# A change to a kernel

A Trainium2 kernel in raw Bass. Each change is traced through the code before it is run; then its result is given, and at the end why.

## The inputs

From the reference program:

~~~python
D_MODEL = 1024
BATCH = 1
SEQ = 1024
DEPTH = 1
DEC_BATCH = 8
DEC_SEQ = 4
PAST_LEN = 8192
PAGE_SIZE = 128
BRANCH_WIDTH = D_MODEL // 2
N_BRANCHES = 3
CONV_A_WIDTH = 31
CONV_A_GROUPS = 8
SGU_CHUNK = 128
SGU_HEADS = 8
CONV_C_WIDTH = 3
N_GROUPS = 4
EXPERTS_PER_GROUP = 8
N_EXPERTS = N_GROUPS * EXPERTS_PER_GROUP
TOP_K = 2
D_FF_EXPERT = D_MODEL // 2
MOE_BLOCK = 128
IN_COLS = 7 * BRANCH_WIDTH + N_BRANCHES * D_MODEL
EPS = 1e-6
kernel_name = "hybrid_conv_sgu_shortconv_hmoe_step"
_drawn_inputs = setup_inputs
def setup_inputs(seed: int = 0) -> dict:
    key = jax.random.key(seed)
    k = jax.random.split(key, 30)
    L, D, W, E, F = DEPTH, D_MODEL, BRANCH_WIDTH, N_EXPERTS, D_FF_EXPERT
    f32 = jnp.float32
    def nrm(i, shape, s):
        return jax.random.normal(k[i], shape, f32) * s
    return {
        "x_prompt": nrm(0, (BATCH, SEQ, D), 1.0),
        "x_sample": nrm(1, (DEC_BATCH, DEC_SEQ, D), 1.0),
        "c_prompt": nrm(2, (BATCH, D), 1.0),
        "c_sample": nrm(3, (DEC_BATCH, D), 1.0),
        "state_conv_a": nrm(4, (L, DEC_BATCH, CONV_A_WIDTH - 1, W), 0.5),
        "state_conv_c": nrm(5, (L, DEC_BATCH, CONV_C_WIDTH - 1, W), 1.0),
        "norm1_g": 1.0 + nrm(6, (L, D), 0.02),
        "norm2_g": 1.0 + nrm(7, (L, D), 0.02),
        "w_ada": nrm(8, (L, D, 6 * D), 0.3 * D ** -0.5),
        "b_ada": nrm(9, (L, 6 * D), 0.02),
        "w_in": nrm(10, (L, D, IN_COLS), D ** -0.5),
        "a_dw_w": nrm(11, (L, CONV_A_WIDTH, W), CONV_A_WIDTH ** -0.5),
        "a_dw_b": nrm(12, (L, W), 0.02),
        "a_norm_g": 1.0 + nrm(13, (L, W), 0.02),
        "a_norm_b": nrm(14, (L, W), 0.02),
        "b_norm_g": 1.0 + nrm(15, (L, W), 0.02),
        "b_norm_b": nrm(16, (L, W), 0.02),
        "b_spatial_w": nrm(17, (L, SGU_HEADS, SGU_CHUNK, SGU_CHUNK), SGU_CHUNK ** -0.5),
        "b_spatial_b": 1.0 + nrm(18, (L, SGU_HEADS, SGU_CHUNK), 0.02),
        "c_conv_w": nrm(19, (L, CONV_C_WIDTH, W), CONV_C_WIDTH ** -0.5),
        "w_branch": nrm(20, (L, N_BRANCHES, W, D), W ** -0.5),
        "w_out": nrm(21, (L, D, D), D ** -0.5),
        "w_router_g": nrm(22, (L, D, N_GROUPS), D ** -0.5),
        "b_router_g": nrm(23, (L, N_GROUPS), 0.01),
        "w_router_e": nrm(24, (L, D, E), D ** -0.5),
        "b_router_e": nrm(25, (L, E), 0.01),
        "w1": nrm(26, (L, E, D, F), D ** -0.5),
        "w3": nrm(27, (L, E, D, F), D ** -0.5),
        "w2": nrm(28, (L, E, F, D), F ** -0.5),
        "final_norm_g": 1.0 + nrm(29, (D,), 0.02),
    }
def setup_inputs(seed=0):
    import zlib
    import numpy as np
    out = dict(_drawn_inputs(seed))
    spreads = {}
    factors = {'norm2_g': 6.913,
     'a_dw_b': 8.0,
     'a_norm_g': 8.0,
     'a_norm_b': 8.0,
     'b_norm_g': 2.907,
     'b_norm_b': 2.8,
     'b_spatial_b': 8.0,
     'b_router_g': 8.0,
     'b_router_e': 8.0,
     'final_norm_g': 2.92}
    for name, (base, spread) in spreads.items():
        noise = np.random.default_rng([zlib.crc32(name.encode()), seed]).standard_normal(out[name].shape)
        drawn = base * np.exp(spread * noise) if base else spread * noise
        out[name] = __import__('jax').numpy.asarray(drawn.astype(out[name].dtype))
    for name, factor in factors.items():
        out[name] = (out[name] * factor).astype(out[name].dtype)
    return out
~~~

## The kernel

This version passes the check below. Parts that the changes do not touch are left out, as marked.

~~~python
import numpy as np
import concourse.bass as bass
from concourse import mybir
from contextlib import ExitStack
F32 = mybir.dt.float32
F32R = mybir.dt.float32r
BF16 = mybir.dt.bfloat16
I32 = mybir.dt.int32
U32 = mybir.dt.uint32
ALU = mybir.AluOpType
ACT = mybir.ActivationFunctionType
AX = mybir.AxisListType
P = 128
D = 1024
KD = D // P
W = D // 2
CW = W // P
SEQ, NS, TS = 1024, 8, 4
SMP = NS * TS
HALF = SEQ // 2
PT = HALF // P
TOK = SEQ + SMP
NT = 2 * PT + 1
KA, KC = 31, 3
HA, HC = KA - 1, KC - 1
# ... lines 26 to 29 left out
EPS = 1e-6
NB_A, NB_C, NB_B = 0, 2, 1
# ... lines 32 to 40 left out
GC0 = B0 + 2 * CW
GB0 = GC0 + 2 * KD
# ... lines 43 to 46 left out
AS, CS = HA + TS, HC + TS
NPAR = KA + KC + 3 + NS * HC
PAR_B, PAR_G, PAR_S, PAR_H = KA + KC, KA + KC + 1, KA + KC + 2, KA + KC + 3
# ... lines 50 to 53 left out
def build(nc, x_prompt, x_sample, c_prompt, c_sample, state_conv_a, state_conv_c, norm1_g, norm2_g,
# ... lines 55 to 59 left out
    with ctx:
        def sem(name):
            return ctx.enter_context(nc.semaphore(name))
# ... lines 63 to 74 left out
        def sb(name, shape, dt=F32):
            t, top[0] = at(name, shape, dt, top[0])
            return t
        TG = [HALF, HALF + SMP]
        TM = TG[1]
# ... lines 80 to 92 left out
        h_hi = sb("h_hi", [P, KD, TM], F32R)
        h_lo = sb("h_lo", [P, KD, TM], F32R)
# ... lines 95 to 99 left out
        act1_hi = sb("act1_hi", [P, CW, TM], F32R)
        act1_lo = sb("act1_lo", [P, CW, TM], F32R)
# ... lines 102 to 104 left out
        v_tok = sb("v_tok", [P, PT + 1, W])
# ... lines 106 to 110 left out
        a_in = sb("a_in", [P, CW, HA + HALF + NS * AS])
        conv = sb("conv", [P, CW, TM])
        xs = sb("xs", [P, 2, D])
        sig = sb("sig", [P, TM])
        chb = sb("chb", [P, TM])
        vT = sb("vT", [P, TM])
        g_at = top[0]
        gq = sb("gq", [P, TM])
        gt = sb("gt", [P, TM])
        htmp, _ = at("htmp", [P, KD, P], F32, g_at)
        ot = [sb(f"ot{s}", [P, TM]) for s in range(2)]
        p_in = sb("p_in", [P, HC + HALF + NS * CS])
        cv = sb("cv", [P, TM])
# ... lines 124 to 129 stand in the diff
        bn_g = sb("bn_g", [P, W])
        bn_b = sb("bn_b", [P, W])
        parT = sb("parT", [P, CW, NPAR])
        n1T = sb("n1T", [P, KD])
        modT = sb("modT", [P, 3 * KD, 9])
        blk64 = sb("blk64", [P, P])
        blk2 = sb("blk2", [P, 2])
# ... lines 137 to 144 stand in the diff
        ny = sb("ny", [P, NT])
        nt_ = sb("nt_", [P, NT])
        r2y = sb("r2y", [P, NT])
        rw = sb("rw", [P, KD, NR])
        rb = sb("rb", [P, NR])
# ... lines 150 to 156 left out
        junk, _ = at("junk", [P, D], F32, act0_at)
# ... lines 158 to 167 left out
        hist, o = at("hist", [HA * TS, 2, W], F32, o)
# ... lines 169 to 190 left out
        yin, _ = at("yin", [P, 2, 2, D], F32, h_at)
# ... lines 192 to 241 left out
        z_free = [sem(f"z_free{s}") for s in range(2)]
        whi_ok, wlo_ok = sem("whi_ok"), sem("wlo_ok")
        item_mm = sem("item_mm")
        x_sq, x_n = sem("x_sq"), sem("x_n")
        hhi_ok, hlo_ok = sem("hhi_ok"), sem("hlo_ok")
        chi_ok, clo_ok = sem("chi_ok"), sem("clo_ok")
# ... lines 248 to 254 stand in the diff
        ot_ok = sem("ot_ok")
        xres_in = sem("xres_in")
        x1_sq = sem("x1_sq")
        ab_in = sem("ab_in")
        h2_ok, h2_out, x1_out = sem("h2_ok"), sem("h2_out"), sem("x1_out")
        st_out = sem("st_out")
        block = ctx.enter_context(nc.Block())
        H2 = TM // 2
        def zv(s, g):
            return z[s][:, 0, 0:HALF] if g == 0 else z[s][:, :, 0:H2]
        def tv(ap, g):
            return ap[:, 0:HALF] if g == 0 else ap[:, 0:TM].rearrange("p (b t) -> p b t", b=2)
        def chunk(t, i):
            return t[:, i, :] if isinstance(i, int) else \
                t[:, bass.ds(i, 1), :].rearrange("p o t -> p (o t)")
# ... lines 270 to 276 left out
        def seqs(ap):
            return ap.rearrange("p (n t) -> p n t", n=NS)
# ... lines 279 to 282 left out
        def slot_use(g, u):
            return NI // 2 * g + u
# ... lines 285 to 287 left out
        def use(s, *name):
            QFILL[name], QUSE[name] = (s, qn[s]), (s, qf[s])
            qn[s] += 1
            qf[s] += name[0] != "ada"
# ... lines 292 to 298 left out
        for t in range(PT):
            use(t % 2, "xT", 0, t)
        for g in range(2):
            if g:
                for i in range(PT):
                    use(0, "h2T", 0, i), use(1, "lg", 0, i)
            else:
                use_ada(range(4, 12))
            for i in range(CW):
                use(0, "vT", g, i)
            for t in range(PT + g):
# ... lines 310 to 321 stand in the diff
            use(0, "oT", g, 0), use(1, "oT", g, 1)
            if g == 0:
                use(0, "xT", 1, PT)
            for n in range(2, KD):
                use(n % 2, "oT", g, n)
        for i in range(PT + 1):
            use(0, "h2T", 1, i), use(1, "lg", 1, i)
        use(0, "rank"), use(1, "cnt"), use(1, "pos"), use(1, "list")
        def q_wait_free(pe, *name, more=0):
            s, n = QUSE[name]
            if n:
                pe.wait_ge(q_free[s], n + more)
            return s
        def q_wait_ready(eng, *name, more=0):
            s, n = QFILL[name]
            eng.wait_ge(q_ready[s], n + 1 + more)
            return s
        def q_wait_read(eng, *name, more=0):
            s, n = QUSE[name]
            eng.wait_ge(q_free[s], n + 1 + more)
# ... lines 342 to 345 left out
        def tiles(g):
            return [(t, P) for t in range(PT)] + ([(PT, SMP)] if g else [])
# ... lines 348 to 350 left out
        XT = [(g, t, rows) for g in range(2) for t, rows in tiles(g)]
        XN = {(g, t): n for n, (g, t, _) in enumerate(XT)}
        XUSE = {(g, t): sum(1 for gg, tt, _ in XT[:n] if tt % 2 == t % 2) for n, (g, t, _) in enumerate(XT)}
# ... lines 354 to 368 left out
        def dense_done(eng):
# ... lines 370 to 373 left out
            q_wait_read(eng, "lg", 1, PT)
# ... lines 375 to 660 left out
        def moe_vector(dve):
            def tt(out, a, b, op):
                return dve.tensor_tensor(out, a, b, op)
            def rsqrt(y, v, t):
                dve.drain()
                dve.tensor_scalar(y.bitcast(I32), v.bitcast(I32), 1, None, ALU.logical_shift_right)
                dve.drain()
                dve.tensor_scalar(y.bitcast(I32), y.bitcast(I32), -1, MAGIC, ALU.mult, ALU.add)
                for _ in range(3):
                    dve.drain()
                    tt(t, y, y, ALU.mult)
                    dve.drain()
                    dve.scalar_tensor_tensor(t, v, -0.5, t, ALU.mult, ALU.mult)
                    dve.drain()
                    last = dve.scalar_tensor_tensor(y, t, 1.5, y, ALU.add, ALU.mult)
                return last
# ... lines 677 to 827 left out
        def _(sp):
# ... lines 829 to 874 left out
        def _(pool):
            def x_load(g, t):
                s, rows = t % 2, dict(tiles(g))[t]
                if XUSE[g, t]:
                    gl, tl, _ = [k for k in XT if k[1] % 2 == s][XUSE[g, t] - 1]
                    q_wait_ready(pool, "xT", gl, tl)
                pool.dma_start(xs[0:rows, s, :], x_rows(g, t)).then_inc(x_in[s], 16)
# ... lines 882 to 898 left out
            pool.memset(a_in[:, :, 0:HA], 0.0).then_inc(consts, 1)
# ... lines 900 to 941 left out
            for j in range(12):
                pool.wait_ge(modr_ok, j + 1)
                pool.dma_start(mod_dram[:, j * 512:(j + 1) * 512], modr[:, j % 2, :]).then_inc(mod_out[j % 2], 16)
                if j == 3:
# ... lines 946 to 949 left out
                    for n in range(NS):
                        pool.dma_start(wsS[n * TS:(n + 1) * TS, :, n * TS:(n + 1) * TS],
                                       wsT[0:TS, :, 0:TS]).then_inc(bd_in, 16)
            def tail_out(g, t, rows):
                r0 = t * P + g * PT * P
                pool.dma_start(x1_dram[bass.ds(r0, rows), :], chunk(xres, t)[0:rows, :]).then_inc(x1_out, 16)
# ... lines 956 to 962 stand in the diff
                    pool.dma_start(new_a_sample[0, :, 0:HA - TS, :], state_conv_a[0, :, TS:HA, :]).then_inc(st_out, 16)
                    q_wait_read(pool, "stA")
                    q_wait_read(pool, "stC")
                    pool.dma_start(new_a_prompt[0, 0], xs[0:HA, 0, 0:W]).then_inc(st_out, 16)
                    pool.dma_start(new_c_prompt[0, 0], xs[0:HC, 1, 0:W]).then_inc(st_out, 16)
                    for n in range(NS):
                        pool.dma_start(new_a_sample[0, n, HA - TS:HA, :], xs[n * TS:(n + 1) * TS, 0, W:D]).then_inc(st_out, 16)
                        pool.dma_start(new_c_sample[0, n], xs[n * TS + TS - HC:(n + 1) * TS, 1, W:D]).then_inc(st_out, 16)
                    pool.wait_ge(v_out, 16)
                pool.wait_ge(blo_ok, CW * (g + 1))
                for t, rows in tiles(g):
# ... lines 974 to 982 left out
                q_wait_read(pool, "oT", g, KD - 1)
# ... lines 984 to 988 left out
            for off, buf in ((3, B2), (4, A2)):
                for n in range(NS):
                    pool.dma_start(buf[n * TS:(n + 1) * TS, :],
                                   mod_dram[1 + n:2 + n, off * D:(off + 1) * D].to_broadcast([TS, D])).then_inc(ab_in, 16)
# ... lines 993 to 995 left out
        def _(act):
            act.dma_start(crow[0:1, :], c_prompt).then_inc(c_in, 16)
            act.dma_start(crow[1:9, :], c_sample).then_inc(c_in, 16)
            def par(dst, src):
# ... lines 1000 to 1021 left out
            def x_square(g, t):
# ... lines 1023 to 1026 left out
                if n:
                    act.wait_ge(x_sq, n)
                act.activation(conv_flat[0:rows, 0:D], xs[0:rows, t % 2, :], ACT.Square,
                               accum_out=ssq[0:rows, n:n + 1]).then_inc(x_sq, 1)
            def h_round(g, t):
                rows = dict(tiles(g))[t]
                q_wait_read(act, "xT", g, t)
                if g and t == 0:
                    act.wait_ge(item_mm, item_no(0, O0 // 2, 0))
                act.activation(h_hi[:, :, t * P:t * P + rows], htmp[:, :, 0:rows], ACT.Copy).then_inc(hhi_ok, 1)
            def w_round(g, u, s, kn=KD):
                act.wait_ge(w_in_sem[s], slot_use(g, u) * 16 + 16)
# ... lines 1039 to 1043 left out
            s = q_wait_ready(act, "par")
            act.activation(parT[:], q[s][:, 0, 0:CW * 64].rearrange("p (c n) -> p c n", n=64)[:, :, 0:NPAR],
                           ACT.Copy).then_inc(q_free[s], 1)
            s = q_wait_ready(act, "n1")
            act.activation(n1T[:], q[s][:, 0, 0:KD], ACT.Copy).then_inc(q_free[s], 1)
            s = q_wait_ready(act, "hist")
# ... lines 1050 to 1054 left out
            s = q_wait_ready(act, "ws")
            act.activation(wsT[:], q[s][:, :, :].rearrange("p b (h t) -> p (b h) t", t=P), ACT.Copy).then_inc(q_free[s], 1)
            q_wait_read(act, "par")
            q_wait_read(act, "ws")
            act.activation(p_hist[:], parT[:, :, PAR_H:NPAR], ACT.Copy).then_inc(aux_ok, 1)
# ... lines 1060 to 1065 left out
            def tail_squares(g):
                q_wait_read(act, "oT", g, KD - 1)
                if g:
                    q_wait_read(act, "lg", 0, PT - 1)
# ... lines 1070 to 1074 left out
            def tail_tile(g, t, rows=P):
                s = q_wait_ready(act, "h2T", g, 0, more=t)
                act.activation(h2T[:, :, 0:rows], q[s][:, :, :].rearrange("p b (k t) -> p (b k) t", t=P)[:, :, 0:rows],
                               ACT.Copy).then_inc(q_free[s], 1)
            for g in range(2):
                T = TG[g]
                def a_chunk(i):
                    act.wait_ge(item_mm, item_no(g, i, 0) + 1)
                    if g or first(i):
                        act.wait_ge(z_free[1], slot_use(g, i))
                    act.activation(tv(sig, g), zv(0, g), ACT.Sigmoid).then_inc(z_free[0], 1)
# ... lines 1086 to 1094 left out
                def c_chunk(i, u, s0):
                    for k in range(3):
                        uk, s = u + (s0 + k) // 2, (s0 + k) % 2
                        if k == 0:
                            act.wait_ge(item_mm, item_no(g, uk, s) + 1)
                            act.activation(tv(chb, g), zv(s, g), ACT.Copy).then_inc(z_free[s], 1)
                        w_round(g, uk + 1, s)
                        if k == 2:
                            act.wait_ge(z_free[s], slot_use(g, uk) + 1)
                            act.activation(chunk(act0_hi, i)[:, 0:T], cv[:, 0:T], ACT.Copy).then_inc(chi_ok, 1)
                if g == 0:
                    q_wait_ready(act, "ada", 11)
# ... lines 1107 to 1111 left out
                def b_item(i, s):
# ... lines 1113 to 1115 left out
                    act.wait_ge(z_free[1 - s], slot_use(g, u) + s)
# ... lines 1117 to 1119 left out
                def b_chunk(i, kn=KD):
                    b_item(i, 0)
                    w_round(g, i + (B0 // 2 + 1), 0)
                    b_item(i, 1)
                    w_round(g, i + (B0 // 2 + 1), 1, kn)
                    s = q_wait_ready(act, "vT", g, 0, more=i)
                    if g:
                        act.activation(v_tok[0:SMP, PT, bass.ds(i * P, P)], q[s][0:SMP, 1, 0:P], ACT.Copy)
                    act.activation(v_tok[:, 0:PT, bass.ds(i * P, P)],
                                   q[s][:, 0, :].rearrange("p (t c) -> p t c", c=P), ACT.Copy).then_inc(q_free[s], 1)
# ... lines 1130 to 1134 left out
                def gate(n0, i, k0=KD, k1=CW):
                    u = i + n0 // 2
                    act.wait_ge(item_mm, item_no(g, u, 0) + 1)
                    act.wait_ge(z_free[1], slot_use(g, u))
                    act.activation(tv(sig, g), zv(0, g), ACT.Sigmoid).then_inc(z_free[0], 1)
                    if k0:
                        w_round(g, u + 1, 0, k0)
                        w_round(g, u + 1, 1, k1)
                with act.Fori(0, KD) as i:
                    gate(GC0, i)
                if g == 0:
                    for s in range(2):
                        act.wait_ge(mod_out[s], 16 * 6)
                else:
                    act.wait_ge(h2_out, 16 * PT)
                    q_wait_read(act, "lg", 0, PT - 1)
                act.wait_ge(bb_ok, PT + g * (PT + 1))
# ... lines 1152 to 1157 stand in the diff
                        act.activation(xs[0:SMP, k, W:D], q[s][0:SMP, 1, :], ACT.Copy).then_inc(q_free[s], 1)
                def squares(cs):
                    for c in cs:
                        q_wait_read(act, "mu", g, c)
                        act.activation(a_in[:, c, 0:T], conv[:, c, 0:T], ACT.Square).then_inc(asq_ok, 1)
                def silus(cs):
                    for c in cs:
                        n = CW * g + c
                        q_wait_read(act, "bc", g, c)
                        if n:
                            act.wait_ge(af_ok, n)
                        gain, shift = parT[:, c, PAR_G:PAR_G + 1], parT[:, c, PAR_S:PAR_S + 1]
                        act.activation(gq[:, 0:T], conv[:, c, 0:T], ACT.Sigmoid, bias=shift, scale=gain)
# ... lines 1171 to 1184 stand in the diff
                    act.wait_ge(alo_ok, CW)
                    x_square(1, 0)
                    x_square(1, 1)
                gate(GA0, KD - 1, None)
                def out_item(j, s, ready=None):
                    u = j + O0 // 2
                    act.wait_ge(item_mm, item_no(g, u, s) + 1)
                    if first(j) or g:
                        if isinstance(j, int):
                            q_wait_ready(act, "oT", g if j else 0, 2 * j - 2 + s if j else KD - 2 + s)
                        else:
                            q_wait_ready(act, "oT", g, 2 + s, more=j - 2)
# ... lines 1197 to 1201 left out
                    last.then_inc(ot_ok if g else z_free[s], 1)
# ... lines 1203 to 1228 left out
        def _(dve):
            def tt(out, a, b, op):
                return dve.tensor_tensor(out, a, b, op)
            def rsqrt(y, v, t):
                dve.drain()
                dve.tensor_scalar(y.bitcast(I32), v.bitcast(I32), 1, None, ALU.logical_shift_right)
                dve.drain()
                dve.tensor_scalar(y.bitcast(I32), y.bitcast(I32), -1, MAGIC, ALU.mult, ALU.add)
                for _ in range(3):
                    dve.drain()
                    tt(t, y, y, ALU.mult)
                    dve.drain()
                    dve.scalar_tensor_tensor(t, v, -0.5, t, ALU.mult, ALU.mult)
                    dve.drain()
                    last = dve.scalar_tensor_tensor(y, t, 1.5, y, ALU.add, ALU.mult)
                return last
            def w_low(g, u, s, kn=KD):
                dve.wait_ge(whi_ok, split_no(g, u, s) + 1)
                tt(w_lo[s][:, 0:kn, :], w_raw[s][:, 0:kn, :], w_hi[s][:, 0:kn, :].bitcast(F32),
                   ALU.subtract).then_inc(wlo_ok, 1)
            def x_norm(g, t):
                n, rows = XN[g, t], dict(tiles(g))[t]
                dve.wait_ge(x_sq, n + 1)
# ... lines 1252 to 1257 left out
            def x_mod(g, t):
                rows = dict(tiles(g))[t]
                dve.drain()
                s = q_wait_ready(dve, "xT", g, t)
# ... lines 1262 to 1278 left out
                tt(h_lo[:, :, t * P:t * P + rows], htmp[:, :, 0:rows],
                   h_hi[:, :, t * P:t * P + rows].bitcast(F32), ALU.subtract).then_inc(hlo_ok, 1)
# ... lines 1281 to 1315 left out
            def conv_taps(g, c, k, first_tap=False):
                src = chunk(a_in, c)
                wt = parT[:, c, k:k + 1] if isinstance(k, int) else parT[:, c, bass.ds(k, 1)]
                parts = [(conv[:, c, 0:HALF], src[:, bass.ds(k, HALF)])]
                if g:
                    parts.append((seqs(conv[:, c, HALF:TM]),
                                  src[:, HA + HALF:].rearrange("p (n t) -> p n t", t=AS)[:, :, bass.ds(k, TS)]))
                dve.drain()
                for out, x in parts:
                    if first_tap:
                        last = dve.tensor_scalar(out, x, wt, parT[:, c, PAR_B:PAR_B + 1], ALU.mult, ALU.add)
                    else:
                        last = dve.scalar_tensor_tensor(out, x, wt, out, ALU.mult, ALU.add)
                return last
# ... lines 1330 to 1338 left out
            def tail_logits(g, t, rows=P):
# ... lines 1340 to 1342 left out
                tt(dst, q[s][0:rows, 0, 0:NR], rb[0:rows, :], ALU.add).then_inc(q_free[s], 1)
            def tail_start(g):
                nt = PT + g
# ... lines 1346 to 1351 left out
            for g in range(2):
                T = TG[g]
                def a_chunk(i):
                    w_low(g, i + 1, 0)
                    s = 1
                    dve.wait_ge(z_free[0], slot_use(g, i) + 1)
# ... lines 1358 to 1363 left out
                    last.then_inc(z_free[1], 1)
# ... lines 1365 to 1370 left out
                if g == 0:
                    dve.wait_ge(consts, N_CONST)
                    q_wait_read(dve, "hist")
# ... lines 1374 to 1389 left out
                def c_chunk(i, u, s0, taps):
# ... lines 1391 to 1398 left out
                    dve.wait_ge(z_free[sh], slot_use(g, uh) + 1)
# ... lines 1400 to 1404 left out
                    last.then_inc(z_free[sc], 1)
# ... lines 1406 to 1411 left out
                    for k in range(KC):
                        dve.drain()
                        wt = parT[:, i, KA + k:KA + k + 1] if isinstance(i, int) else \
                            parT[:, bass.ds(i, 1), KA + k:KA + k + 1].rearrange("p a b -> p (a b)")
                        parts = [(cv[:, 0:HALF], p_in[:, k:k + HALF])]
# ... lines 1417 to 1419 left out
                        for out, x in parts:
                            if k == 0:
                                dve.tensor_scalar(out, x, wt, None, ALU.mult)
                            else:
                                dve.scalar_tensor_tensor(out, x, wt, out, ALU.mult, ALU.add)
                    for k in taps[len(taps) // 2:]:
                        conv_taps(g, 0, k)
                    dve.drain()
                    dve.wait_ge(item_mm, item_no(g, ub, sb_) + 1)
                    tt(tv(cv, g), zv(sb_, g), tv(cv, g), ALU.mult).then_inc(z_free[sb_], 1)
                    w_low(g, ub + 1, sb_)
                    n = i + CW * g
                    dve.wait_ge(chi_ok, n + 1)
                    tt(chunk(act0_lo, i)[:, 0:T], cv[:, 0:T], chunk(act0_hi, i)[:, 0:T].bitcast(F32),
                       ALU.subtract).then_inc(clo_ok, 1)
                conv_taps(g, 0, 0, True)
# ... lines 1436 to 1442 stand in the diff
                    dve.wait_ge(gq_ok, n + 1)
                    dve.tensor_scalar(gt[:, 0:T], gq[:, 0:T], GELU1, GELU0, ALU.mult, ALU.add)
                    dve.drain()
                    tt(tv(gt, g), tv(gt, g), zv(s, g), ALU.mult).then_inc(gt_ok, 1)
                    dst = vT
                    if s == 0:
                        if first(i):
                            q_wait_ready(dve, "vT", g, 0, more=i - 1)
                        out = tv(vT, g)
                    else:
                        out = tv(chunk(u_sb, i), g)
                    dve.wait_ge(gs_ok, n + 1)
                    tt(out, tv(gq, g), zv(s, g), ALU.mult).then_inc(z_free[s], 1)
# ... lines 1456 to 1474 stand in the diff
                        w_low(g, u + 1, 0, k0)
                    dve.wait_ge(z_free[0], slot_use(g, u) + 1)
                    dve.wait_ge(item_mm, item_no(g, u, 1) + 1)
                    m = chunk(macc, i)
                    if b == NB_C:
                        tt(tv(m, g), zv(1, g), tv(sig, g), ALU.mult).then_inc(z_free[1], 1)
                    else:
                        tt(tv(chb, g), zv(1, g), tv(sig, g), ALU.mult).then_inc(z_free[1], 1)
                        dve.drain()
                        last = tt(m[:, 0:T], m[:, 0:T], chb[:, 0:T], ALU.add)
                        if b == NB_A:
# ... lines 1486 to 1505 stand in the diff
                    src = q[s][:, 0, 0:CW * rows].rearrange("p (c t) -> p c t", t=rows)
                    ut = u_sb[:, :, t * P:t * P + rows]
                    dve.drain()
                    if rows == P:
                        tt(tmp, src, s_bias[:], ALU.add).then_inc(q_free[s], 1)
                    else:
                        for c in range(CW):
                            last = tt(seqs(tmp[:, c, :]), seqs(src[:, c, :]),
                                      s_bias[:, c:c + 1, 0:TS].to_broadcast([P, NS, TS]), ALU.add)
# ... lines 1515 to 1535 stand in the diff
                if g:
                    spatial(PT, SMP)
                for c in range(CW):
                    dve.wait_ge(bhi_ok, CW * g + c + 1)
                    tt(act1_lo[:, c, 0:T], u_sb[:, c, 0:T], act1_hi[:, c, 0:T].bitcast(F32), ALU.subtract).then_inc(blo_ok, 1)
                def parts_of(c, s):
                    p = [(conv[:, c, 0:HALF], q[s][:, 0, :])]
                    return p + [(conv[:, c, HALF:TM], q[s][:, 1, 0:SMP])] if g else p
                def centre(cs):
                    for c in cs:
                        s = q_wait_ready(dve, "mu", g, c)
                        for x, m in parts_of(c, s):
                            last = tt(x, x, m, ALU.subtract)
# ... lines 1549 to 1555 stand in the diff
                        last = dve.tensor_scalar(rs_v[0:rows, cc, t, :], src[0:rows, cc, t, :], EPS, None, ALU.add)
                    last.then_inc(q_free[s], 1)
                    a, b, c = (x[:, cc, :, :].rearrange("p c t j -> p (c t j)") for x in (rs_y, rs_v, rs_t))
                    rsqrt(a, b, c).then_inc(rs_ok, 1)
                def normed(c):
                    s = q_wait_ready(dve, "bc", g, c)
# ... lines 1562 to 1564 left out
                def silus(cs):
                    normed(cs[0])
                    for c in cs:
                        n = CW * g + c
                        if c + 1 in cs:
                            normed(c + 1)
                        dve.wait_ge(ay_ok, n + 1)
# ... lines 1572 to 1594 stand in the diff
                    x_norm(1, 0)
                    x_norm(1, 1)
                gated(NB_A, GA0, KD - 1, None)
                def out_smp(j, s):
                    if not g:
# ... lines 1600 to 1603 left out
                    tt(seqs(ot[s][:, HALF:TM]), seqs(zsample(s)), g1.unsqueeze(2).to_broadcast([P, NS, TS]),
                       ALU.mult).then_inc(z_free[s], 1)
                def out_add(j, s):
                    if isinstance(j, int):
                        q_wait_ready(dve, "oT", g, 2 * j + s)
                    else:
                        q_wait_ready(dve, "oT", g, 2 + s, more=j - 1)
# ... lines 1611 to 1615 left out
                    tt(x, q[s][:, 0, :].rearrange("p (t c) -> p t c", c=P), x, ALU.add).then_inc(q_free[s], 1)
# ... lines 1617 to 1656 left out
        def _(pe):
# ... lines 1658 to 1666 left out
            s = q_wait_free(pe, "hist")
# ... lines 1668 to 1672 left out
            s = q_wait_free(pe, "ws")
# ... lines 1674 to 1676 left out
            s = q_wait_free(pe, "sic")
# ... lines 1678 to 1681 left out
            q_wait_read(pe, "sic")
# ... lines 1683 to 1706 left out
            def item(g, u, s, hi, lo, kn=KD):
                pe.wait_ge(wlo_ok, split_no(g, u, s) + 1)
                if g or first(u):
                    pe.wait_ge(z_free[s], slot_use(g, u))
                for b, t0, t1 in halves(g):
                    for k in range(kn):
                        out = z[s][:, b, 0:t1 - t0]
                        pe.matmul(out, w_hi[s][:, k, :], hi[:, k, t0:t1], start=(k == 0), stop=False)
                        pe.matmul(out, w_hi[s][:, k, :], lo[:, k, t0:t1], start=False, stop=False)
                        last = pe.matmul(out, w_lo[s][:, k, :], hi[:, k, t0:t1], start=False, stop=(k == kn - 1))
                last.then_inc(item_mm, 1)
# ... lines 1718 to 1724 left out
            def logits(g, t, rows=P):
                q_wait_read(pe, "h2T", g, 0, more=t)
# ... lines 1727 to 1731 left out
            for g in range(2):
                T = TG[g]
                pe.wait_ge(hlo_ok, PT + g * (PT + 1))
# ... lines 1735 to 1747 left out
                if g == 0:
                    for j in range(4, 12):
                        if j == 4:
                            q_wait_free(pe, "ada", 4)
# ... lines 1752 to 1756 left out
                def v_chunk(i):
# ... lines 1758 to 1761 left out
                    pe.wait_ge(z_free[0], slot_use(g, i + B0 // 2) + 1)
# ... lines 1763 to 1767 left out
                def pairs(n0, lo, hi_, xh, xl):
                    if hi_ == lo + 1:
                        item(g, lo + n0 // 2, 0, h_hi, h_lo)
                        item(g, lo + n0 // 2, 1, xh, xl, CW)
                        return
                    with pe.Fori(lo, hi_) as i:
                        item(g, i + n0 // 2, 0, h_hi, h_lo)
                        item(g, i + n0 // 2, 1, xh, xl, CW)
                pe.wait_ge(clo_ok, CW * (g + 1))
                pairs(GC0, 0, PT, act0_hi, act0_lo)
                def spatial(t, rows=P):
                    s = q_wait_free(pe, "sp", g, t)
                    pe.wait_ge(vn_ok, PT + g * (PT + 1))
                    if t == PT:
                        pe.wait_ge(bd_in, 16 * NS)
                    for h in range(HEADS):
                        ws = wsT[:, h, :] if t < PT else wsS[:, h, :]
                        last = pe.matmul(q[s][64 * (h % 2):64 * (h % 2) + 64, 0, (h // 2) * rows:(h // 2 + 1) * rows],
                                         v_tok[0:rows, t, 64 * h:64 * h + 64], ws, start=True, stop=True)
                    last.then_inc(q_ready[s], 1)
                spatial(0)
                for i in range(PT, KD):
                    if i - PT + 1 < PT:
                        spatial(i - PT + 1)
                    elif g:
                        spatial(PT, SMP)
                    pairs(GC0, i, i + 1, act0_hi, act0_lo)
                if g:
                    for name, src, n in (("stA", a_tail, HA), ("stC", p_tail, HC)):
                        s = q_wait_free(pe, name)
                        for c in range(CW):
# ... lines 1799 to 1842 stand in the diff
                pairs(GA0, 1, KD, act0_hi, act0_lo)
                def out_item(j, s):
                    u = j + O0 // 2
                    pe.wait_ge(w_in_sem[s], slot_use(g, u) * 16 + 16)
                    pe.wait_ge(z_free[s], slot_use(g, u))
# ... lines 1848 to 1852 left out
                def out_transpose(j, s):
                    if isinstance(j, int):
                        q_wait_free(pe, "oT", g, 2 * j + s)
                    else:
                        pe.wait_ge(q_free[s], QUSE["oT", g, 2 + s][1] + (j - 1))
                    pe.wait_ge(z_free[s], slot_use(g, j + O0 // 2) + 1)
# ... lines 1859 to 1892 left out
def kernel(**inputs):
# ... lines 1894 to 1897 left out
    for name in _INS:
        a = np.ascontiguousarray(inputs[name])
        arrays[f"in_{name}_dram"] = a
        args.append(nc.dram_tensor(f"in_{name}_dram", a.shape, mybir.dt.from_np(a.dtype), kind="ExternalInput").ap())
    for i, shape in enumerate(_OUTS):
        args.append(nc.dram_tensor(f"out_{i}_dram", shape, F32, kind="ExternalOutput").ap())
# ... lines 1904 to 1906 left out
~~~

## The check

Each version is built for the chip and then run in the instruction-level simulator with its race detector on. The run must end, and the outputs must be finite and agree with the reference within bounds. A version can fail by a data race, a semaphore race, a deadlock, NaN or inf, wrong values, a read of memory that it has not written, or a refusal by the build. The simulator fills memory that was never written with NaN and refuses most reads of bytes that still belong to an earlier tile.

## Change 1, to the kernel above

~~~diff
--- before.py
+++ after.py
@@ -124,6 +124,7 @@
         a_tail = sb("a_tail", [P, CW, HA + SMP])
         p_tail = sb("p_tail", [P, CW, HC + SMP])
         p_hist = sb("p_hist", [P, CW, NS * HC])
+        tap_s = sb("tap_s", [P, 2, 2, SMP])
         wsT = sb("wsT", [P, HEADS, P])
         wsS = sb("wsS", [SMP, HEADS, SMP])
         s_bias = sb("s_bias", [P, CW, P])
@@ -137,8 +138,8 @@
         rs_v = sb("rs_v", [P, CW, PT + 1, 2])
         rs_y = sb("rs_y", [P, CW, PT + 1, 2])
         rs_t = sb("rs_t", [P, CW, PT + 1, 2])
-        bn6 = sb("bn6", [P, 6])
-        mv = sb("mv", [P, 2])
+        bn6 = sb("bn6", [P, PT + 1, 6])
+        mv = sb("mv", [P, PT + 1, 2])
         ssq = sb("ssq", [P, NT])
         ssq2 = sb("ssq2", [P, NT])
         nv = sb("nv", [P, NT])
@@ -248,7 +249,7 @@
         gt_ok, gs_ok, gq_ok = sem("gt_ok"), sem("gs_ok"), sem("gq_ok")
         vT_ok, vn_ok, v_out = sem("vT_ok"), sem("vn_ok"), sem("v_out")
         bb_ok, bhi_ok, blo_ok = sem("bb_ok"), sem("bhi_ok"), sem("blo_ok")
-        cnv_ok = sem("cnv_ok")
+        cnv_ok, cnvp_ok = sem("cnv_ok"), sem("cnvp_ok")
         asq_ok, rs_ok, ay_ok, af_ok, ahi_ok, alo_ok = (
             sem(n) for n in ("asq_ok", "rs_ok", "ay_ok", "af_ok", "ahi_ok", "alo_ok"))
         macc_ok = sem("macc_ok")
@@ -310,12 +311,11 @@
                 use(t % 2, "sp", g, t)
             if g:
                 use(0, "stA"), use(1, "stC")
-            for c in range(3):
+            for c in range(CW):
                 use(c % 2, "mu", g, c)
-            use(1, "var", g, 0)
-            for c in range(3):
+            use(1, "var", g)
+            for c in range(CW):
                 use(c % 2, "bc", g, c)
-            use(0, "mu", g, 3), use(1, "var", g, 3), use(0, "bc", g, 3)
             if g == 0:
                 for t in range(PT):
                     use(t % 2, "xT", 1, t)
@@ -956,7 +956,42 @@
                 n_ = before_wait(pool, PT * g + t + 1)
                 pool.wait_ge(h2_ok, n_)
                 pool.dma_start(h2_dram[bass.ds(r0, rows), :], h2s[0:rows, :]).then_inc(h2_out, 16)
+            def conv_taps(g):
+                q_wait_read(pool, "par")
+                q_wait_read(pool, "hist")
+                pool.wait_ge(z_free[1], slot_use(g, CW - 1) + 1)
+                pool.wait_ge(x_sq, (PT, 2 * PT + 1)[g])
+                if g:
+                    pool.wait_ge(alo_ok, CW)
+                pool.wait_ge(hlo_ok, (PT, 2 * PT + 1)[g])
+                samples = a_in[:, 2:4, HA + HALF:].rearrange("p c (n t) -> p c n t", t=AS)
+                def product(k):
+                    for c in range(2):
+                        wt, bias = parT[:, 2 + c, k:k + 1], parT[:, 2 + c, PAR_B:PAR_B + 1]
+                        parts = [(a_in[:, 2 + c, k:k + HALF], conv[:, 2 + c, 0:HALF] if k == 0 else
+                                  xs[:, k % 2, c * HALF:(c + 1) * HALF])]
+                        if g:
+                            parts.append((samples[:, c, :, k:k + TS], seqs(conv[:, 2 + c, HALF:TM]) if k == 0 else
+                                          seqs(tap_s[:, k % 2, c, :])))
+                        for x, out in parts:
+                            if k == 0:
+                                pool.tensor_scalar(out, x, wt, bias, ALU.mult, ALU.add)
+                            else:
+                                pool.tensor_scalar(out, x, wt, None, ALU.mult)
+                product(0)
+                product(1)
+                for k in range(1, KA):
+                    pool.drain()
+                    if k + 1 < KA:
+                        product(k + 1)
+                    if g:
+                        sums = conv[:, 2:4, HALF:TM]
+                        pool.tensor_tensor(sums, tap_s[:, k % 2, :, :], sums, ALU.add)
+                    sums = conv[:, 2:4, 0:HALF]
+                    last = pool.tensor_tensor(sums, xs[:, k % 2, :].rearrange("p (c t) -> p c t", c=2), sums, ALU.add)
+                last.then_inc(cnvp_ok, 1)
             for g in range(2):
+                conv_taps(g)
                 if g == 1:
                     pool.wait_ge(vn_ok, 2 * PT + 1)
                     pool.dma_start(new_v_sample[0].rearrange("n t c -> (n t) c"), v_tok[0:SMP, PT, :]).then_inc(v_out, 16)
@@ -1152,6 +1187,7 @@
                 for c in range(CW):
                     act.activation(act1_hi[:, c, 0:T], u_sb[:, c, 0:T], ACT.Copy).then_inc(bhi_ok, 1)
                 if g:
+                    act.wait_ge(cnvp_ok, 2)
                     for k, rows in ((0, HA), (1, HC)):
                         s = q_wait_ready(act, ("stA", "stC")[k])
                         act.activation(xs[0:rows, k, 0:W], q[s][0:rows, 0, :], ACT.Copy)
@@ -1171,14 +1207,13 @@
                         act.activation(gt[:, 0:T], conv[:, c, 0:T], ACT.Identity, bias=shift, scale=gain).then_inc(ay_ok, 1)
                         act.wait_ge(af_ok, n + 1)
                         act.activation(act0_hi[:, c, 0:T], conv[:, c, 0:T], ACT.Copy).then_inc(ahi_ok, 1)
-                squares(range(3))
+                squares(range(CW))
                 gate(GB0, 0)
-                silus(range(3))
-                with act.Fori(1, KD - 1) as i:
+                silus([0, 1])
+                gate(GB0, 1)
+                silus([2, 3])
+                with act.Fori(2, KD) as i:
                     gate(GB0, i)
-                squares([3])
-                gate(GB0, KD - 1)
-                silus([3])
                 with act.Fori(0, KD - 1) as i:
                     gate(GA0, i)
                 if g == 0:
@@ -1436,7 +1471,6 @@
                 with dve.Fori(0, CW // 2) as i:
                     c_chunk(i * 2, i * 3 + C0 // 2, 0, [i * 15 + (1 + k) for k in range(8)])
                     c_chunk(i * 2 + 1, i * 3 + (C0 // 2 + 1), 1, [i * 15 + (9 + k) for k in range(7)])
-                cnv = [CW * g]
                 def b_item(i, s):
                     n = i * 2 + (2 * CW * g + s)
                     u = i + B0 // 2
@@ -1456,19 +1490,19 @@
                 def b_chunk(i, taps, kn=KD):
                     b_item(i, 0)
                     w_low(g, i + (B0 // 2 + 1), 0)
-                    for k in taps[:4]:
+                    for k in taps[:1]:
                         conv_taps(g, 1, k)
                     b_item(i, 1)
                     w_low(g, i + (B0 // 2 + 1), 1, kn)
-                    for k in taps[4:]:
+                    for k in taps[1:]:
                         conv_taps(g, 1, k)
                 if g:
                     dve.wait_ge(x1_out, 16 * PT)
                 conv_taps(g, 1, 0, True)
-                b_chunk(0, range(1, 9))
+                b_chunk(0, range(1, 3))
                 with dve.Fori(1, CW - 1) as i:
-                    b_chunk(i, [i * 8 + (k + 1) for k in range(8)])
-                b_chunk(CW - 1, range(25, 31), CW)
+                    b_chunk(i, [i * 2 + (k + 1) for k in range(2)])
+                b_chunk(CW - 1, range(7, 9), CW)
                 def gated(b, n0, i, k0=KD, k1=CW):
                     u = i + n0 // 2
                     if k0:
@@ -1486,20 +1520,27 @@
                             last.then_inc(macc_ok, 1)
                     if k0:
                         w_low(g, u + 1, 1, k1)
-                def v_norm(t, rows=P):
-                    v = chunk(v_tok, t)[0:rows, :]
-                    dve.bn_stats(bn6[0:rows, :], v)
+                def v_stats():
+                    nt = PT + g
+                    for t, rows in tiles(g):
+                        dve.bn_stats(bn6[0:rows, t, :], v_tok[0:rows, t, :])
                     dve.drain()
-                    dve.bn_aggr(mv[0:rows, :], bn6[0:rows, :])
+                    for t, rows in tiles(g):
+                        dve.bn_aggr(mv[0:rows, t, :], bn6[0:rows, t, :])
                     dve.drain()
-                    dve.tensor_scalar(nv[0:rows, 0:1], mv[0:rows, 1:2], EPS, None, ALU.add)
-                    rsqrt(ny[0:rows, 0:1], nv[0:rows, 0:1], nt_[0:rows, 0:1])
+                    dve.tensor_scalar(nv[:, 0:nt], mv[:, 0:nt, 1:2].rearrange("p t o -> p (t o)"), EPS, None, ALU.add)
+                    rsqrt(ny[:, 0:nt], nv[:, 0:nt], nt_[:, 0:nt])
+                def v_norm(ts):
+                    vs = [(t, r, v_tok[0:r, t, :]) for t, r in tiles(g) if t in ts]
                     dve.drain()
-                    dve.tensor_scalar(v, v, mv[0:rows, 0:1], ny[0:rows, 0:1], ALU.subtract, ALU.mult)
+                    for t, r, v in vs:
+                        dve.tensor_scalar(v, v, mv[0:r, t, 0:1], ny[0:r, t:t + 1], ALU.subtract, ALU.mult)
                     dve.drain()
-                    tt(v, v, bn_g[0:rows, :], ALU.mult)
+                    for t, r, v in vs:
+                        tt(v, v, bn_g[0:r, :], ALU.mult)
                     dve.drain()
-                    tt(v, v, bn_b[0:rows, :], ALU.add).then_inc(vn_ok, 1)
+                    for t, r, v in vs:
+                        tt(v, v, bn_b[0:r, :], ALU.add).then_inc(vn_ok, 1)
                 def spatial(t, rows=P):
                     s = q_wait_ready(dve, "sp", g, t)
                     tmp = gt[:, 0:CW * rows].rearrange("p (c t) -> p c t", t=rows)
@@ -1515,21 +1556,21 @@
                         last.then_inc(q_free[s], 1)
                     dve.drain()
                     tt(ut, tmp, ut, ALU.mult).then_inc(bb_ok, 1)
-                conv_taps(g, 2, 0, True)
                 q_wait_read(dve, "vT", g, CW - 1)
-                if g:
-                    v_norm(PT, SMP)
-                with dve.Fori(0, PT) as i:
+                k = 9
+                for i in range(KD):
                     gated(NB_C, GC0, i)
-                    v_norm(i)
-                    for k in range(3):
-                        conv_taps(g, 2, i * 3 + (1 + k))
-                k = 1 + 3 * PT
-                for i in range(PT, KD):
-                    gated(NB_C, GC0, i)
-                    spatial(i - PT)
-                    for _ in range(4 if i < KD - 2 else 5):
-                        last = conv_taps(g, 2, k)
+                    if i == 0:
+                        v_stats()
+                    elif i < 3:
+                        v_norm((2 * i - 2, 2 * i - 1))
+                    elif i == 3:
+                        if g:
+                            v_norm((PT,))
+                    else:
+                        spatial(i - PT)
+                    for _ in range((2, 2, 2, 4, 3, 3, 3, 3)[i]):
+                        last = conv_taps(g, 1, k)
                         k += 1
                 assert k == KA
                 last.then_inc(cnv_ok, 1)
@@ -1549,7 +1590,7 @@
                         last.then_inc(q_free[s], 1)
                 def inverse(cs):
                     c0, n = cs[0], len(cs)
-                    s = q_wait_ready(dve, "var", g, c0)
+                    s = q_wait_ready(dve, "var", g)
                     src = q[s][:, 0, 0:CW * (PT + 1) * 2].rearrange("p (c t j) -> p c t j", c=CW, j=2)
                     cc = slice(c0, c0 + n)
                     for t, rows in tiles(g):
@@ -1572,23 +1613,14 @@
                         tt(conv[:, c, 0:T], gq[:, 0:T], gt[:, 0:T], ALU.mult).then_inc(af_ok, 1)
                         dve.wait_ge(ahi_ok, n + 1)
                         tt(act0_lo[:, c, 0:T], conv[:, c, 0:T], act0_hi[:, c, 0:T].bitcast(F32), ALU.subtract).then_inc(alo_ok, 1)
-                centre(range(3))
-                conv_taps(g, 3, 0, True)
+                centre(range(CW))
                 gated(NB_B, GB0, 0)
-                inverse(range(3))
-                silus(range(3))
-                with dve.Fori(1, KD - 2) as i:
+                inverse(range(CW))
+                silus([0, 1])
+                gated(NB_B, GB0, 1)
+                silus([2, 3])
+                with dve.Fori(2, KD) as i:
                     gated(NB_B, GB0, i)
-                    for k in range(5):
-                        conv_taps(g, 3, i * 5 + (k - 4))
-                gated(NB_B, GB0, KD - 2)
-                for k in range(26, 31):
-                    last = conv_taps(g, 3, k)
-                last.then_inc(cnv_ok, 1)
-                centre([3])
-                gated(NB_B, GB0, KD - 1)
-                inverse([3])
-                silus([3])
                 with dve.Fori(0, KD - 1) as i:
                     gated(NB_A, GA0, i)
                 if g == 0:
@@ -1799,44 +1831,42 @@
                             transposed(q[s][0:n, 0, c * P:(c + 1) * P], src[:, c, 0:n])
                             last = transposed(q[s][0:SMP, 1, c * P:(c + 1) * P], src[:, c, n:n + SMP])
                         last.then_inc(q_ready[s], 1)
-                def mean(c, n_cnv):
+                def mean(c):
                     s = q_wait_free(pe, "mu", g, c)
-                    pe.wait_ge(cnv_ok, n_cnv)
+                    pe.wait_ge(cnv_ok if c < 2 else cnvp_ok, g + 1)
                     last = pe.matmul(q[s][:, 0, :], blk64[:], conv[:, c, 0:HALF], start=True, stop=True)
                     if g:
                         last = pe.matmul(q[s][:, 1, 0:SMP], blk64[:], conv[:, c, HALF:TM], start=True, stop=True)
                     last.then_inc(q_ready[s], 1)
                 def variance(cs):
-                    s = q_wait_free(pe, "var", g, cs[0])
+                    s = q_wait_free(pe, "var", g)
                     for c in cs:
                         pe.wait_ge(asq_ok, CW * g + c + 1)
                         for t, rows in tiles(g):
                             o = (c * (PT + 1) + t) * 2
                             last = pe.matmul(q[s][0:rows, 0, o:o + 2], a_in[:, c, t * P:t * P + rows], blk2[:], start=True, stop=True)
                     last.then_inc(q_ready[s], 1)
-                def spread(c, n_rs):
+                def spread(c):
                     s = q_wait_free(pe, "bc", g, c)
-                    pe.wait_ge(rs_ok, n_rs)
+                    pe.wait_ge(rs_ok, g + 1)
                     for t, rows in tiles(g):
                         for j in range(2):
                             last = pe.matmul(q[s][64 * j:64 * j + 64, t // PT, (t % PT) * P:(t % PT) * P + rows],
                                              rs_y[0:rows, c, t, j:j + 1].to_broadcast([rows, 64]),
                                              ident[0:rows, 0:rows], start=True, stop=True)
                     last.then_inc(q_ready[s], 1)
-                for c in range(3):
-                    mean(c, 2 * g + 1)
+                for c in range(CW):
+                    mean(c)
+                item(g, GB0 // 2, 0, h_hi, h_lo)
+                variance(range(CW))
                 pe.wait_ge(blo_ok, CW * (g + 1))
-                item(g, GB0 // 2, 0, h_hi, h_lo)
-                variance(range(3))
                 item(g, GB0 // 2, 1, act1_hi, act1_lo, CW)
-                for c in range(3):
-                    spread(c, 2 * g + 1)
-                pairs(GB0, 1, KD - 1, act1_hi, act1_lo)
-                mean(3, 2 * g + 2)
-                item(g, GB0 // 2 + KD - 1, 0, h_hi, h_lo)
-                variance([3])
-                item(g, GB0 // 2 + KD - 1, 1, act1_hi, act1_lo, CW)
-                spread(3, 2 * g + 2)
+                spread(0)
+                spread(1)
+                pairs(GB0, 1, 2, act1_hi, act1_lo)
+                spread(2)
+                spread(3)
+                pairs(GB0, 2, KD, act1_hi, act1_lo)
                 item(g, GA0 // 2, 0, h_hi, h_lo)
                 pe.wait_ge(alo_ok, CW * (g + 1))
                 item(g, GA0 // 2, 1, act0_hi, act0_lo, CW)
~~~

### Trace

1. Hunks in order.
- New `tap_s` [P,2,2,SMP]; `bn6` becomes [P,5,6], `mv` [P,5,2]; new semaphore `cnvp_ok`.
- `use` list: four "mu", one "var" on slot 1, four "bc".
- Pool: new `conv_taps(g)` writes `conv[:,2:4]`, with `xs` and `tap_s` as scratch, and increments `cnvp_ok`.
- Act: `cnvp_ok >= 2` before the state copies into `xs`; `squares` over four chunks, `silus` in two pairs.
- DVE: `cnv` removed; two taps per `b_chunk`; `v_norm` split into `v_stats` and `v_norm(ts)`; the gate loop finishes chunk 1; "var" key; `centre` and `inverse` over four chunks; chunk 2 and 3 taps leave.
- PE: `mean` waits on `cnv_ok` or `cnvp_ok`; `variance` rekeyed; `spread` waits for `rs_ok` >= g + 1; the `blo_ok` wait moved.

2. Constants: P=128, HALF=512, PT=4, SMP=32, TM=544, CW=4, KD=8, KA=31. `tiles(0)` is t=0..3 with 128 rows. `tiles(1)` adds (4, 32).

3. Who writes the widened `mv`? The only printed writer is `dve.bn_aggr(mv[0:rows, t, :], bn6[0:rows, t, :])`.
- g=0: rows=128 for t=0..3, so `mv[0:128, 0:4, :]` is written. The read `mv[:, 0:nt, 1:2]` has nt=4 and is covered.
- g=1: t=4 has rows=32, so only `mv[0:32, 4, :]` is written.
- The next read is `dve.tensor_scalar(nv[:, 0:nt], mv[:, 0:nt, 1:2]..., EPS, None, ALU.add)` with nt=5 on all 128 partitions. It takes `mv[32:128, 4, 1]`.

4. Does anything else fill those bytes? At g=0 column 4 is never touched. The diff adds no memset of `mv`. The old `mv` was [P,2], fully written by `bn_aggr` before each use, and the old read was limited to `mv[0:rows, 1:2]`. The pool's initial memsets around line 899 are partly left out; no printed line initialises `mv`. `sb` allocates at `top[0]`, a fresh range. So 96 partitions × 4 bytes are read unwritten at g=1, i=0, on every schedule.

5. How far does it travel? NaN would enter `nv[32:128,4]`, then `ny` and `nt_` through `rsqrt`. `v_norm((PT,))` uses only `mv[0:32,4,0:1]` and `ny[0:32,4:5]`, so `v_tok` stays clean. The later user of `nv` column 4 (`tail_start`) has its body left out. A similar wide read exists in `inverse`: `rs_v[0:rows, cc, t, :]` is written by rows, and `rsqrt` reads all of `rs_v[:, cc]`, t=4 included. That read passes today; whether `rs_v` is initialised lies in omitted lines, so it gives `mv` no cover. The fault met is the read itself, which the check lists as a failure.

6. Pool loop by hand. `product(0)` writes `conv[:,2+c]`; `product(1)` writes `xs[:,1]`.
- k=1: drain, `product(2)` into `xs[:,0]`, add `xs[:,1]` into `conv`.
- k=2: drain, `product(3)` into `xs[:,1]`, add `xs[:,0]`.
- k=29: drain, `product(30)` into `xs[:,0]`, add `xs[:,1]`.
- k=30: drain, add `xs[:,0]`; `cnvp_ok` goes on this last add.
Each read of a scratch half follows its write across a `pool.drain()`, as does each overwrite and each `sums` update. The Trainium skill, page "PSUM — Partial Sum Buffer", says a drain waits for the engine to go fully idle. Operands are SBUF only and in and out share partitions. All 31 taps are summed once. At g=1 the sample add precedes the signalling add without a drain; each core handles its own 16 partitions of both instructions in queue order.

7. Is `a_in` chunk 2..3 ready? `pool.wait_ge(z_free[1], slot_use(g, 3) + 1)` matches the DVE `last.then_inc(z_free[1], 1)` of `a_chunk(3)`. The halo and history copies at lines 1365 to 1389 are left out, so their order against the pool's reads of `a_in[:, 2+c, 0:30]` cannot be settled. At g=0 the halo comes from the pool's own memset, signalled on `consts`; no printed pool wait on `consts` precedes `product(0)`, and lines 900 to 941 and 946 to 949 are left out. This remains a possible race.

8. Is `xs` free? At g=0, `hlo_ok >= 4` follows `x_mod` of tiles 0..3, which waited for the "xT" transposes that read `xs`. At g=1, `hlo_ok >= 9` covers all nine tiles. After the g=0 taps, the x loads for g=1 into `xs` come from the pool in lines 974 to 982, after `pool.wait_ge(blo_ok, ...)`; the deciding lines are left out, and `blo_ok` is not downstream of `cnvp_ok`. This too stays open. The act copies into `xs` at g=1 are closed by `act.wait_ge(cnvp_ok, 2)`.

9. Is `conv` free for the pool? `x_square` writes `conv_flat`; `x_sq >= 4` and `x_sq >= 9` cover it. At g=1, `alo_ok >= 4` covers the last g=0 readers, the `act0_lo` subtractions. `squares` overwrites `a_in[:, c]` after `q_wait_read(act, "mu", g, c)`; for c=2,3 that follows `mean`, which waited `cnvp_ok >= g+1`.

10. Can the pool block others at g=1? It waits `hlo_ok >= 9` before `v_out`; the x loads it needs were issued in its g=0 trip. The taps delay the later Pool DMAs of the same trip, and what waits on `cnvp_ok`. PE "stA" precedes `mean`, and act's wait on `cnvp_ok` depends only on the pool. No cycle appears.

11. DVE tap count for chunk 1: tap 0; `b_chunk(0)` 1,2; Fori i=1 gives 3,4, i=2 gives 5,6; last 7,8; then 2+2+2+4+3+3+3+3=22 from k=9, ending at 31. `cnv_ok` rises once per g, matching `g + 1`. Chunk 0 finishes earlier on the DVE, with drains between.

12. `vn_ok` per g: 2+2 at i=1,2, plus 1 at i=3 for g=1; totals 4 and 9, as PE waits after pairs 0..3. `spatial(i - PT)` starts at i=4. `rs_ok` rises once per g.

13. Slot order. Slot 0: mu0, mu2, bc0, bc2. Slot 1: mu1, mu3, var, bc1, bc3. PE `spread(0)`, `spread(1)` follow `inverse`, which frees "var". `silus([0,1])` runs `normed(0)`, `normed(1)` and frees both slots. Act `gate(GB0,1)` needs PE pair 1 and follows act `silus([0,1])`, already fed. `spread(2)`, `spread(3)` then feed `silus([2,3])`. The moved `blo_ok` wait still precedes the item that reads `act1_lo`; the slot-0 item reads only `h_hi`, `h_lo`.

14. Space grows by about 512+96+32 bytes per partition; the total cannot be formed.

15. Weighing. The read of `mv[32:128, 4, 1]` in `v_stats` at g=1 is certain on every schedule and ranks first. The races of steps 7 and 8 are possible only and rest on omitted lines. The forecast is a failure by reading unwritten memory, with NaN on the way as the alternative label.

Verdict before the run: it reads memory that it has not written, or goes out of bounds (chance of passing: 17 in 100).

### Result

The version failed with a data race.

~~~text
RaceCondition: Single-core race (core 0)
WRITE(xs_79) without proper synchronization with prior op READ(xs_79) which is Pool instruction #151, but this WRITE is only synchronized with Pool instructions through #150. The current op is SDMA packets on SWDGE queue 0 (qPoolDynamic) engines 0,1,2,3,4,5,6,7,8,9,10,11,12,13,14,15 (#29 on engine 0).
Prior Instruction I-1084 :  PL TensorTensor out=[dt.float32@conv_78_set+1088:[[2176, 128], [544, 2], [1, 512]]] in=[dt.float32@xs_79_set:[[2048, 128], [1, 1024]], dt.float32@conv_78_set+1088:[[2176, 128], [544, 2], [1, 512]]] op=AluOpType.add  update:S[cnvp_ok]++1
Current Instruction I-1091 :  PL DMACopy wait:S[q_ready0]>=9 out=[dt.float32@xs_79_set:[[2048, 128], [1, 1024]]] in=[dt.float32@in_x_prompt_dram_set+524288:[[1024, 128], [1, 1024]]] queue=qPoolDynamic mode=Copy oob_is_err=True cce_op=AluOpType.bypass single_packet=False ant_dge_precooked=False  update:S[x_in0]+=16
~~~

## Trying a fix

Step 8 left this race open. The reader, I-1084, is the k=30 add of g=0, which updates `cnvp_ok`; the writer, I-1091, loads x tile (1, 0) into `xs`, waiting only `q_ready0` >= 9. Pool must await its own `cnvp_ok`; `mv` of step 3 is mended too.

~~~diff
--- before.py
+++ after.py
@@ -991,4 +991,5 @@
                     last = pool.tensor_tensor(sums, xs[:, k % 2, :].rearrange("p (c t) -> p c t", c=2), sums, ALU.add)
                 last.then_inc(cnvp_ok, 1)
+                pool.wait_ge(cnvp_ok, g + 1)
             for g in range(2):
                 conv_taps(g)
@@ -1523,4 +1524,6 @@
                 def v_stats():
                     nt = PT + g
+                    if g:
+                        dve.memset(mv[:, PT, :], 0.0)
                     for t, rows in tiles(g):
                         dve.bn_stats(bn6[0:rows, t, :], v_tok[0:rows, t, :])
~~~

Every later Pool DMA now follows the completed add, including the load into the other half of `xs`. The wait needs only Pool's own earlier work, so it adds no cycle. The memset covers `mv[32:128, 4, :]`, and the existing drain orders it before `bn_aggr`. Neither edit adds space. The unprinted halo copies and tail code at g=1 may still hide another fault, which keeps the chance moderate. Chance of passing: 66 in 100.

The patched version passed the check.

The run confirms that nothing else failed once both edits were in; the patched version was not run on a chip. The wait cures the race. "Pool must await" is too strong: a drain there, or the wait inside `x_load` for the loads of g=1 alone, would also order this pair. The placement also holds DMAs that never touch `xs`, such as `new_v_sample`, behind the last add. No run tested the `mv` memset alone, so "mended" is unproven.

## Why change 1 failed

A DMA issued on the Pool queue is not ordered after an earlier Pool compute instruction without a drain or a semaphore wait. The message shows this, and the Trainium skill, page "GPSIMD Engine Reference", agrees: consecutive Pool instructions are no barrier. Before the change no printed Pool compute read `xs`, so the "xT" wait was enough.

The trace in hindsight. Step 8 reached the pair but stopped at "the deciding lines are left out". Only the call site is omitted: `x_load` is printed with one wait, on "xT", and `conv_taps` ends with no drain. Step 6 checked drains only inside the loop.

Step 15 ranked the `mv` read first and set the race aside as "possible only"; `cnvp_ok` is new, so no unchanged line can wait on it directly. A left-out drain, or a left-out wait on something downstream of it, was still possible; the message shows that none ordered this load. The `mv` read comes at g=1, whose work needs this very load, so the race is met earlier.

Whether the `mv` read was a fault stays unsettled. Omitted lines may write those bytes first, so "on every schedule" in step 4 and "certain" in step 15 are not shown by the printed code; the `rs_v` read noted in step 5 pointed that way. The patched version writes the bytes itself. The halo accesses of step 7 are in the patched version too, and its run reported nothing there.

To carry over. When a change makes Pool compute use a DMA landing buffer as scratch, check the last Pool access against the next DMA into that buffer, even one issued from the Pool queue: a wait on the issuing engine that can pass only after that instruction has completed (on its own semaphore or on one downstream of it), or, for a DMA issued from the Pool queue, a drain, must stand between them.
